# A change to a kernel

A Trainium2 kernel in Tile. Each change is traced through the code before it is run; then its result is given, and at the end why.

## The inputs

From the reference program:

~~~python
D_MODEL = 1024
BATCH = 1
SEQ = 512
DEPTH = 2
N_MIXERS = 2
N_A = (DEPTH + 1) // 2
N_B = DEPTH // 2
HG_HEAD_DIM = 128
HG_HEADS = D_MODEL // HG_HEAD_DIM
HG_DIM = HG_HEADS * HG_HEAD_DIM
HG_CHUNK = 64
D_INNER = 2 * D_MODEL
SSM_HEAD_DIM = 64
SSM_HEADS = D_INNER // SSM_HEAD_DIM
SSM_GROUPS = 8
SSM_HPG = SSM_HEADS // SSM_GROUPS
SSM_STATE = 128
SSM_CONV = 5
SSD_CHUNK = 128
GN = SSM_GROUPS * SSM_STATE
CONV_DIM = D_INNER + 2 * GN
B_PROJ = 2 * D_INNER + 2 * GN + 2 * SSM_HEADS
D_FF = ((8 * D_MODEL // 3 + 255) // 256) * 256
FFN_CONV = 3
EPS = 1e-6
kernel_name = "hgrn2_mamba2_convglu_bidir_hybrid"
_first_inputs = setup_inputs
_narrow_inputs = setup_inputs
~~~

The reference program's inputs, by name, type and shape:

~~~text
x: float32 [1, 512, 1024]
norm1_w: float32 [2, 1024]
norm2_w: float32 [2, 1024]
a_w_in: float32 [1, 1024, 5120]
a_lb_logits: float32 [3, 1024]
a_norm_w: float32 [1, 128]
a_w_out: float32 [1, 1024, 1024]
b_w_in: float32 [1, 1024, 6208]
b_conv_w: float32 [1, 5, 4096]
b_conv_b: float32 [1, 4096]
b_dt_bias: float32 [1, 2, 32]
b_a_log: float32 [1, 2, 32]
b_d_skip: float32 [1, 32]
b_norm_w: float32 [1, 2048]
b_w_out: float32 [1, 2048, 1024]
ffn_w_in: float32 [2, 1024, 5632]
ffn_conv_w: float32 [2, 3, 2816]
ffn_conv_b: float32 [2, 2816]
ffn_w_out: float32 [2, 2816, 1024]
final_norm_w: float32 [1024]
~~~

## The kernel

This version passes the check below. Parts that the changes do not touch are left out, as marked.

~~~python
from collections import deque
from contextlib import ExitStack
from itertools import chain
import concourse.bass as bass
import concourse.tile as tile
from concourse import mybir
from concourse._compat import with_exitstack
from concourse.masks import make_identity
F32 = mybir.dt.float32
F32R = mybir.dt.float32r
I32 = mybir.dt.int32
U8 = mybir.dt.uint8
AF = mybir.ActivationFunctionType
ALU = mybir.AluOpType
PSUM = bass.MemoryType.PSUM
DRAM = bass.MemoryType.DRAM
P = 128
Q = 32
T = 512
NB = T // P
D = 1024
ND = D // P
EPS = 1e-6
HGH = 8
DI = 2048
NG = 8
NH = 32
DFF = 2816
NFF = DFF // P
FHALF = (12, 10)
PAIRS = (66, 138, 214, 291)
LEVELS = (0, 5, 18, 32, 45)
ENDS = ((50, 55, 61, 67), (56, 61, 67, 74))
MAMBA = [(c[0], int(c[1:])) for c in "p0 z0 p1 z1 p2 w2 o1 p3 o2 p4 w4 o1 p5 o2 p6 w6 p7 o10".split()]
STEPS = (33, 44, 45, 53, 56, 60, 64, 70, 89)
LATE = {0: 21, 1: 1, 2: 4, 3: 4, 4: 2, 5: 3, 6: 3}
DTCOL = 64
SZ = 4
ARTANH = (0.11619523831039165, 0.1085165786592581, 0.14296291676788242, 0.19999850679099573, 0.33333333668798704)
def fl(t):
    return t.rearrange("p a b -> p (a b)")
def view(ap, offset, dims):
    return bass.AP(tensor=ap.tensor, offset=ap.offset + offset, ap=[ap.ap[0], *dims])
@with_exitstack
def tile_trunk(ctx: ExitStack, tc: tile.TileContext, x, norm1_w, norm2_w, a_w_in, a_lb_logits, a_norm_w, a_w_out,
# ... lines 46 to 48 left out
    V, A, G, PE = nc.vector, nc.scalar, nc.gpsimd, nc.tensor
    cst = ctx.enter_context(tc.tile_pool(name="cst", bufs=1))
    wp = ctx.enter_context(tc.tile_pool(name="wp", bufs=2))
    ps = ctx.enter_context(tc.tile_pool(name="ps", bufs=3, space=PSUM))
    dram = ctx.enter_context(tc.tile_pool(name="dram", bufs=1, space=DRAM))
    def proj_ps():
        return ps.tile([P, T], F32, tag="pp", name="pp", bufs=3)
    def misc_ps():
        return ps.tile([P, T], F32, tag="pm", name="pm", bufs=5)
    ident = cst.tile([P, P], F32, name="ident")
    make_identity(nc, ident)
    ones_r = cst.tile([P, P], F32R, name="ones")
    A.activation(ones_r, ident, AF.Copy, scale=0.0, bias=1.0)
    ones = ones_r.bitcast(F32)
    nhalf = cst.tile([P, NB], F32, name="nhalf")
    A.activation(nhalf, ones[:, 0:NB], AF.Copy, scale=-0.5)
    h = [cst.tile([P, T], F32, name=f"h{d}") for d in range(ND)]
    uhi = [cst.tile([P, T], F32R, name=f"uhi{d}") for d in range(ND)]
    ulo = [cst.tile([P, T], F32R, name=f"ulo{d}") for d in range(ND)]
    rbc = cst.tile([P, T], F32, name="rbc")
    ssum = cst.tile([P, T], F32, name="ssum")
    rtok = cst.tile([P, NB], F32, name="rtok")
    masks = {}
    colp = cst.tile([P, 4, P], F32, name="colp")
    coln = cst.tile([P, 16], F32, name="coln")
    dtbias = cst.tile([P, 1], F32, name="dtbias")
    nega = cst.tile([P, 1], F32, name="nega")
    lb = cst.tile([P, 8], F32, name="lb")
    olb = cst.tile([P, 8], F32, name="olb")
    W_N1 = (4, 0)
    def col(w, i):
        return (coln if w[0] == 4 else colp[:, w[0], :])[:, w[1] + i:w[1] + i + 1]
    def pv(p):
        return p.rearrange("p (a b) -> p a b", b=P)
    def bmask(m):
        return m.unsqueeze(1).to_broadcast([P, NB, m.shape[1]])
    plan, ready = deque(), deque()
    def want(key, parts, nk):
        n = 4 if sum(x.shape[1] for x in parts) <= 256 else 2
        for k0 in range(0, nk, n):
            plan.append((key, [x[k0 * P:min(nk, k0 + n) * P] for x in parts]))
    def want_out(key, w_out, k0, nk):
        for c in range(4):
            want((key, c), [w_out[k0 * P:(k0 + nk) * P, c * 256:(c + 1) * 256]], nk)
    def load(parts):
        nk, c = parts[0].shape[0] // P, sum(x.shape[1] for x in parts)
        raw = wp.tile([P, 2, 512] if c > 256 else [P, 4, 256], F32, tag="raw", name="raw", bufs=3)
        c0 = 0
        for src in parts:
            n = src.shape[1]
            nc.sync.dma_start(raw[:, :nk, c0:c0 + n], src.rearrange("(k p) c -> p k c", p=P))
            c0 += n
        return raw, nk, c0
    def halves(raw, nk, c0):
        shape = [P, 2, 512] if c0 > 256 else [P, 4, 256]
        hi = wp.tile(shape, F32R, tag="whi", name="whi", bufs=4)
        lo = wp.tile(shape, F32R, tag="wlo", name="wlo", bufs=4)
        r = raw[:, :nk, :c0]
        A.copy(hi[:, :nk, :c0], r)
        V.tensor_tensor(lo[:, :nk, :c0], r, hi[:, :nk, :c0].bitcast(F32), ALU.subtract)
        return hi, lo
    def fetch(n):
        while plan and len(ready) < n:
            k, parts = plan.popleft()
            ready.append((k, halves(*load(parts))))
    def take(key, ahead=2):
        got = []
        while (ready or plan) and (ready[0][0] if ready else plan[0][0]) == key:
            if not ready:
                k, parts = plan.popleft()
                ready.append((k, halves(*load(parts))))
            got.append(ready.popleft()[1])
        assert got, key
        fetch(ahead)
        def part(i, k, c0, n=P):
            return got[k // 4][i][:, k % 4, c0:c0 + n]
        return part
    def next_piece(key):
        if not ready:
            fetch(1)
        k, got = ready.popleft()
        assert k == key, (k, key)
        fetch(2)
        return got
    def mm3(dst, lhi, llo, rhi, rlo, start, stop):
        PE.matmul(dst, lhi, rhi, start=start, stop=False)
        PE.matmul(dst, lhi, rlo, start=False, stop=False)
        PE.matmul(dst, llo, rhi, start=False, stop=stop)
    def proj_ch(p, w, c0):
        yield from proj_chs([(p, w, c0)])
    def proj_chs(ps):
        for k in range(ND):
            for p, w, c0 in ps:
                mm3(p, w(0, k, c0), w(1, k, c0), uhi[k], ulo[k], k == 0, k == ND - 1)
            if k % 2:
                yield 2 * len(ps)
    def proj_tok(p, w, blks):
        for i, b in enumerate(blks):
            bs = slice(b * P, b * P + P)
            for k in range(ND):
                mm3(p[:, i * 256:(i + 1) * 256], uhi[k][:, bs], ulo[k][:, bs], w(0, k, 0, 256), w(1, k, 0, 256),
                    k == 0, k == ND - 1)
                if k % 4 == 3:
                    yield 2
    def weave(fill, jobs, t=0):
        todo = sorted(((t, i) for i, (_, times) in enumerate(jobs) for t in times), reverse=True)
        for c in fill:
            t += c
            while todo and todo[-1][0] <= t:
                next(jobs[todo.pop()[1]][0], None)
        while todo:
            next(jobs[todo.pop()[1]][0], None)
    def run(g):
        for _ in g:
            pass
    def prep(d, w, tmp):
        split(d, w, h[d])
        squares(d, tmp)
    def split(d, w, src):
        A.activation(uhi[d], src, AF.Copy, scale=col(w, d))
        V.scalar_tensor_tensor(ulo[d], src, col(w, d), uhi[d].bitcast(F32), ALU.mult, ALU.subtract)
    def squares(d, tmp):
        if d == 0:
            A.activation(ssum, h[d], AF.Square)
        else:
            sq = tmp.tile([P, T], F32, tag="pr", name="sq", bufs=2)
            A.activation(sq, h[d], AF.Square)
            V.tensor_tensor(ssum, ssum, sq, ALU.add)
    def sums():
        pst = misc_ps()
        for b in range(NB):
            for j in range(0, P, Q):
                PE.matmul(pst[j:j + Q, b:b + 1], ssum[:, b * P + j:b * P + j + Q], ones[:, 0:1], start=True, stop=True)
        return pst
    def stats(tmp):
        pst = sums()
        ms = tmp.tile([P, NB], F32, tag="ms", name="ms", bufs=2)
        V.tensor_scalar(ms, pst[:, 0:NB], 1.0 / D, EPS, ALU.mult, ALU.add)
        G.tensor_tensor(rtok, ms, nhalf, ALU.pow)
    def diagonals(tmp):
        hi, lo = (tmp.tile([P, T], F32R, tag="pr", name=n, bufs=2) for n in ("dhi", "dlo"))
        for b in range(NB):
            bs, r = slice(b * P, (b + 1) * P), rtok[:, b:b + 1]
            V.tensor_scalar(hi[:, bs], ident, r, None, ALU.mult)
            V.scalar_tensor_tensor(lo[:, bs], ident, r, hi[:, bs].bitcast(F32), ALU.mult, ALU.subtract)
        return hi, lo
    def spread(dg):
        pb = misc_ps()
        for n, d in enumerate(dg):
            PE.matmul(pb, ones_r, d, start=n == 0, stop=n == 1)
        A.copy(rbc, pb)
    def scales(tmp):
        stats(tmp)
        dg = diagonals(tmp)
        yield
        spread(dg)
        yield
    def out_proj(key, yhi, ylo, after):
        nk = len(yhi)
        for c in range(4):
            w = take((key, c))
            for i in range(2):
                d = 2 * c + i
                p = proj_ps()
                for k in range(nk):
                    mm3(p, w(0, k, i * P), w(1, k, i * P), yhi[k], ylo[k], k == 0, k == nk - 1)
                    if k % 2:
                        yield 2
                V.tensor_tensor(h[d], h[d], p, ALU.add)
                if after is not None:
                    after(d)
    w_in = a_w_in[0]
    for j in range(HGH // 2):
        for i in range(5):
            want(("a", j, i), [w_in[:, 1024 * i + 256 * j:1024 * i + 256 * (j + 1)]], ND)
    want_out("ao0", a_w_out[0], 0, 6)
    want_out("ao1", a_w_out[0], 6, 2)
    def want_ffn(l):
        w_in, f = ffn_w_in[l], 0
        for n in FHALF:
            for f0 in range(f, f + n, 2):
                want((l, "g", f0), [w_in[:, f0 * P:f0 * P + 256]], ND)
                want((l, "v", f0), [w_in[:, DFF + f0 * P:DFF + f0 * P + 256]], ND)
            want_out((l, f), ffn_w_out[l], f, n)
            f += n
    want_ffn(0)
    w_in = b_w_in[0]
    nout = 0
    for step in MAMBA:
        g = step[1]
        if step[0] == "p":
            want(("bc", g), [w_in[:, 4096 + P * g:4096 + P * (g + 1)], w_in[:, 5120 + P * g:5120 + P * (g + 1)]], ND)
            if g == 0:
                want("dt", [w_in[:, 6144:6208]] * 2, ND)
            want(("x", g), [w_in[:, 2048 + 256 * g:2048 + 256 * (g + 1)]], ND)
        elif step[0] in "zw":
            want(("z", g), [w_in[:, 256 * g:256 * (g + (1 if step[0] == "z" else 2))]], ND)
        else:
            for n in range(g):
                k, c = min(nout // 4 * 2, 6), nout % 4
                k1 = min(k + 2, 7)
                want((("bo", k), c), [b_w_out[0][2 * k * P:2 * k1 * P, c * 256:(c + 1) * 256]], 2 * (k1 - k))
                nout += 1
    assert nout == 16
    want_out(("bo", 7), b_w_out[0], 14, 2)
    want_ffn(1)
    xp_ctx = ExitStack()
    ip = xp_ctx.enter_context(tc.tile_pool(name="inp", bufs=1, reuse_waits="tile"))
    xt = ip.tile([P, 4, NB, 256], F32, name="xt")
    rows = ip.tile([P, 4, P], F32, name="rows")
    n1 = ip.tile([16, P], F32, name="n1")
    nc.scalar.dma_start(n1, norm1_w.rearrange("l (d p) -> (l d) p", p=P))
    def load_x(c):
        nc.sync.dma_start(xt[:, c], x[0, :, c * 256:(c + 1) * 256].rearrange("(b p) f -> p b f", p=P))
    def rowload(g, r, src):
        n = src.shape[0]
        nc.sync.dma_start(rows[r:r + n, g, :], src)
        return (g, r)
    parts = [plan.popleft()[1] for _ in range(4)]
    raws = [None] * 4
    raws[0] = load(parts[0])
    load_x(0)
    load_x(1)
    raws[2] = load(parts[2])
    load_x(2)
    load_x(3)
    raws[1] = load(parts[1])
    W_LB = rowload(0, 24, a_lb_logits.rearrange("l (d p) -> (l d) p", p=P))
    W_N2 = rowload(0, 0, norm2_w.rearrange("l (d p) -> (l d) p", p=P))
    W_FN = rowload(0, 16, final_norm_w.rearrange("(d p) -> d p", p=P))
    W_AN = rowload(0, 48, a_norm_w)
    W_BN = rowload(0, 49, b_norm_w.rearrange("l (d p) -> (l d) p", p=P))
    W_CB = rowload(0, 65, b_conv_b.rearrange("l (d p) -> (l d) p", p=P))
# ... lines 282 to 285 left out
    W_FW = [rowload(2, 32, fw[0]), rowload(3, 0, fw[1])]
    W_FB = rowload(3, 66, ffn_conv_b.rearrange("l (d p) -> (l d) p", p=P))
    for r in (0, 64):
        nc.sync.dma_start(dtbias[r:r + 64], b_dt_bias[0].rearrange("a (b c) -> (a b) c", c=1))
        nc.sync.dma_start(nega[r:r + 64], b_a_log[0].rearrange("a (b c) -> (a b) c", c=1))
    raws[3] = load(parts[3])
    def convcol(tap, i):
        return colp[:, 1 + tap // 4, (tap % 4) * 32 + i:(tap % 4) * 32 + i + 1]
    def first_masks():
        si = ip.tile([P, P], I32, name="si")
        ti = ip.tile([P, P], I32, name="ti")
        G.iota(si, pattern=[[0, P]], base=0, channel_multiplier=1)
        G.iota(ti, pattern=[[1, P]], base=0, channel_multiplier=0)
        xf = ip.tile([P, Q], F32, name="xf")
        ge = ip.tile([P, Q], F32, name="ge")
# ... lines 301 to 305 left out
        masks[0] = cst.tile([P, Q], U8, name="m0")
        V.tensor_scalar(masks[0], xf, 0.0, None, ALU.is_equal)
        for m in (2, 4, 8, 16):
            masks[m] = cst.tile([P, Q], U8, name=f"m{m}")
            V.tensor_scalar(ge, xf, float(m), None, ALU.is_ge)
            V.scalar_tensor_tensor(masks[m], xf, float(2 * m), ge, ALU.is_lt, ALU.mult)
    def params():
# ... lines 313 to 317 left out
        lmx = ip.tile([P, 8], F32, name="lmx")
        lex = ip.tile([P, 3, 8], F32, name="lex")
        lsm = ip.tile([P, 8], F32, name="lsm")
# ... lines 321 to 334 left out
    def come(*ds):
        for d in ds:
            px[d] = misc_ps()
            for b in range(NB):
                PE.transpose(px[d][:, b * P:(b + 1) * P], xt[:, d // 2, b, (d % 2) * P:(d % 2 + 1) * P], ident)
    def stay(*ds):
        for d in ds:
            V.tensor_copy(h[d], px[d])
    first = [proj_ps(), proj_ps(), proj_ps(), misc_ps()]
    def first_products(t, k0, nk, w):
        for k in range(k0, k0 + nk):
            for i in range(2):
                ws = slice(i * P, (i + 1) * P)
                mm3(first[2 * t + i], w[0][:, k % 4, ws], w[1][:, k % 4, ws], uhi[k], ulo[k], k == 0, k == ND - 1)
    mU = cst.tile([P, P], U8, name="mU")
    with tc.manual_schedule(engines={mybir.EngineType.PE, mybir.EngineType.DVE, mybir.EngineType.Activation}):
        pt = misc_ps()
# ... lines 352 to 383 left out
        sq = ip.tile([P, 4, 256], F32, name="sq")
        sqs = ip.tile([P, NB], F32, name="sqs")
# ... lines 386 to 390 left out
        ms = ip.tile([P, NB], F32, name="ms")
# ... lines 392 to 404 left out
    def hgrn2():
        st = ExitStack()
        pool = st.enter_context(tc.tile_pool(name="hg", bufs=1, reuse_waits="tile"))
        yhi = [pool.tile([P, T], F32R, name=f"yhi{i}") for i in range(HGH)]
        ylo = [pool.tile([P, T], F32R, name=f"ylo{i}") for i in range(HGH)]
        def t2k(tag, bufs, name=None):
            return pool.tile([P, T], F32, tag=tag, name=name or tag, bufs=bufs)
        heads = {}
        def proj_pair(j):
# ... lines 414 to 416 left out
            for i in range(2):
# ... lines 418 to 428 left out
                F.append(pool.tile([P, 2, T], F32, tag="F", name="F", bufs=2))
            def gate(i, dr, w, p=None):
                if p is None:
                    p = proj_ps()
                    yield from proj_ch(p, w, i * P)
                t = t2k("pr", 2)
                V.tensor_tensor(t, p, rbc, ALU.mult)
                A.activation(t, t, AF.Sigmoid)
                hd = 2 * j + i
                V.tensor_scalar(F[i][:, dr, :], t, olb[:, hd:hd + 1], lb[:, hd:hd + 1], ALU.mult, ALU.add)
# ... lines 439 to 445 left out
            v = pool.tile([P, NB, 256], F32, tag="v", name="v", bufs=2)
# ... lines 447 to 465 left out
        def mix(hd):
            q, F, v, g = heads[hd]
            i = hd % 2
            KF, QB, QF, KB = range(4)
            kq = pool.tile([P, 4, T], F32, tag="kq", name="kq", bufs=2)
# ... lines 471 to 475 left out
            atd = pool.tile([P, NB, Q], F32, tag="atd", name="atd", bufs=2)
            def strips(lhs, rhs, p):
                for b in range(NB):
                    for j in range(0, P, Q):
                        PE.matmul(p[j:j + Q, b * Q:(b + 1) * Q], lhs(b * P + j), rhs(b * P + j), start=True, stop=True)
            def pq(p):
                return p.rearrange("p (a b) -> p a b", b=Q)
            def keys(m):
                km = t2k("km", 4)
                A.copy(km.rearrange("p (a b c) -> p a b c", b=2, c=m),
                       view(kq, 0, [[2 * m, T // (2 * m)], [3 * T + m, 2], [1, m]]))
                return lambda o: km[:, o:o + Q]
            def queries(m):
                qm = t2k("qm", 2)
                A.copy(qm.rearrange("p (a b c) -> p a b c", b=2, c=m),
                       view(kq, T, [[2 * m, T // (2 * m)], [T + m, 2], [1, m]]))
                return lambda o: qm[:, o:o + Q]
            def widen(tot, m):
                n2, w = T // (2 * m), T // m
                def tv(half):
                    return view(tot, half, [[w, 2], [2, n2], [0, m]])
                qk2 = view(kq, QF * T + m, [[T, 2], [2 * m, n2], [1, m]])
                kq1 = view(kq, 0, [[T, 2], [2 * m, n2], [1, m]])
                V.tensor_tensor(qk2, qk2, tv(0), ALU.mult)
                V.tensor_tensor(kq1, kq1, tv(1), ALU.mult)
                nt = pool.tile([P, 2, n2], F32, tag=f"tot{m}", name=f"tot{m}", bufs=2 if m > 2 else 1)
                V.tensor_tensor(nt, view(tot, 0, [[w, 2], [2, n2]]), view(tot, 1, [[w, 2], [2, n2]]), ALU.mult)
                return nt
# ... lines 504 to 548 left out
            for a, bl in zip((KF, KB), blocks):
# ... lines 550 to 552 left out
                kt.append(pool.tile([P, 3 * P], F32, tag="kt", name="kt", bufs=2))
# ... lines 554 to 556 left out
            for dr, bl in enumerate(blocks):
# ... lines 558 to 561 left out
                sd = pool.tile([P, 3, P], F32, tag="sd", name="sd", bufs=2)
# ... lines 563 to 577 left out
            ss = pool.tile([P, NB], F32, tag="ss", name="ss", bufs=2)
# ... lines 579 to 581 left out
            rs = pool.tile([P, NB], F32, tag="rs", name="rs", bufs=2)
# ... lines 583 to 594 left out
        def fill():
            for j in range(HGH // 2):
                yield from proj_pair(j)
            yield from out_proj("ao0", yhi[:6], ylo[:6], None)
        def both(a, b):
            for _ in LEVELS:
                next(a)
                next(b)
                yield
# ... lines 604 to 612 left out
    def ffn(l, last):
        st = ExitStack()
        ypool = st.enter_context(tc.tile_pool(name="fy", bufs=1, reuse_waits="tile"))
        pool = st.enter_context(tc.tile_pool(name="ffn", bufs=1, reuse_waits="tile"))
        gp = [pool.tile([P, T + 2], F32, name=f"gp{i}") for i in range(2)]
# ... lines 618 to 620 left out
        def gate(f, p):
            g = gp[f % 2]
            V.tensor_tensor(g[:, 1:T + 1], p, rbc, ALU.mult)
            c = pool.tile([P, T], F32, tag="c", name="c", bufs=2)
            A.activation(c, g[:, 0:T], AF.Identity, scale=col(W_FW[l], f), bias=col(W_FB, l * NFF + f))
            for k in (1, 2):
                V.scalar_tensor_tensor(c, g[:, k:k + T], col(W_FW[l], k * NFF + f), c, ALU.mult, ALU.add)
            s = pool.tile([P, T], F32, tag="s", name="s", bufs=3)
            A.activation(s, c, AF.Silu)
            V.tensor_tensor(s, s, rbc, ALU.mult)
            return s
        def val(s, p):
            V.tensor_tensor(s, s, p, ALU.mult)
            yh = ypool.tile([P, T], F32R, tag="yh", name="yh", bufs=13)
            yl = ypool.tile([P, T], F32R, tag="yl", name="yl", bufs=13)
            A.copy(yh, s)
            V.tensor_tensor(yl, s, yh.bitcast(F32), ALU.subtract)
            return yh, yl
        def proj(w, i):
            p = proj_ps()
            run(proj_ch(p, w, i * P))
            return p
# ... lines 643 to 664 left out
    def mamba():
        st = ExitStack()
        ypool = st.enter_context(tc.tile_pool(name="my", bufs=1, reuse_waits="tile"))
        pool = st.enter_context(tc.tile_pool(name="mb", bufs=1, reuse_waits="tile"))
        NR = 2 * NH
        H = T // 2
        def t2k(tag, bufs):
            return pool.tile([P, T], F32, tag=tag, name=tag, bufs=bufs)
        col_t = pool.tile([P, NB, NR], F32, name="col_t")
        ec_t = pool.tile([P, NB, NR], F32, name="ec_t")
        dec_t = pool.tile([P, NB, NR], F32, name="dec_t")
        dt_t = pool.tile([P, NB, NR], F32, name="dt_t")
        al_b = pool.tile([P, NR, NB], F32, name="al_b")
        dsk = pool.tile([P, NH], F32, name="dsk")
        ac_d = dram.tile([NR, T], F32, name="ac_d")
        al_d = dram.tile([NR, NB], F32, name="al_d")
        nc.gpsimd.dma_start(dsk, b_d_skip.to_broadcast([P, NH]))
        xp = [pool.tile([P, T + 4], F32, name=f"xp{i}") for i in range(2)]
# ... lines 683 to 685 left out
        def conv(p, i, ch, tag, bufs):
            t = xp[i % 2]
            V.tensor_tensor(t[:, 2:T + 2], p, rbc, ALU.mult)
            c = t2k(tag, bufs)
            A.activation(c, t[:, 0:T], AF.Identity, scale=convcol(0, ch), bias=col(W_CB, ch))
            for k in range(1, 5):
                V.scalar_tensor_tensor(c, t[:, k:k + T], convcol(k, ch), c, ALU.mult, ALU.add)
            A.activation(c, c, AF.Silu)
            return c
        def r128(tag, bufs=2):
            return t2k(tag, bufs)[:, 0:H]
        def steps(x1):
            bias, na = dtbias, nega
            e, s, s2, acc = r128("sz", SZ), r128("th", 1), r128("pr"), r128("E1")
            V.tensor_scalar(x1, x1, bias, None, ALU.add)
            A.activation(e, x1, AF.Abs)
            A.activation(e, e, AF.Exp, scale=-1.0)
            V.tensor_scalar(s, e, 2.0, None, ALU.add)
            V.reciprocal(s, s)
            V.tensor_tensor(s, s, e, ALU.mult)
            V.tensor_tensor(s2, s, s, ALU.mult)
            V.tensor_scalar(acc, s2, ARTANH[0], None, ALU.mult)
            for k in ARTANH[1:]:
                V.scalar_tensor_tensor(acc, acc, k, s2, ALU.add, ALU.mult)
            V.scalar_tensor_tensor(s, acc, 1.0, s, ALU.add, ALU.mult)
            V.tensor_scalar(x1, x1, 0.0, None, ALU.max)
            dt = r128("E0", 5)
            V.scalar_tensor_tensor(dt, s, 2.0, x1, ALU.mult, ALU.add)
            la, cu = r128("R", 4), r128("R", 4)
            V.tensor_scalar(la, dt, na, None, ALU.mult)
            V.tensor_scalar(e, dt, 1e-38, None, ALU.max)
            A.activation(e, e, AF.Ln)
            al = pool.tile([P, 2], F32, name="al")
            for r0 in range(0, P, NR):
                fw, bw = slice(r0, r0 + NH), slice(r0 + NH, r0 + NR)
                for b in range(2):
                    bs = slice(b * P, (b + 1) * P)
                    V.tensor_tensor_scan(cu[fw, bs], ones[fw], la[fw, bs], 0.0, ALU.mult, ALU.add)
                    rev = [[-1, P]]
                    V.tensor_tensor_scan(view(cu[bw], b * P + P - 1, rev), ones[bw], view(la[bw], b * P + P - 1, rev),
                                         0.0, ALU.mult, ALU.add)
                V.tensor_copy(al[fw], view(cu[fw], P - 1, [[P, 2]]))
                V.tensor_copy(al[bw], view(cu[bw], 0, [[P, 2]]))
            for i in range(2):
                nc.sync.dma_start(ac_d[:, i * H:(i + 1) * H], cu[i * NR:(i + 1) * NR])
                nc.sync.dma_start(al_d[:, 2 * i:2 * i + 2], al[i * NR:(i + 1) * NR])
            nc.sync.dma_start(al_b, al_d.rearrange("(o a) b -> o a b", o=1).to_broadcast([P, NR, NB]))
            V.tensor_tensor(e, e, cu, ALU.subtract)
            yield
            for src, dst, fn in ((cu, ec_t, AF.Exp), (e, col_t, AF.Copy), (dt, dt_t, AF.Copy)):
                pt = misc_ps()
                for b in range(2):
                    PE.transpose(pt[:, b * P:(b + 1) * P], src[:, b * P:(b + 1) * P], ident)
                A.activation(dst.rearrange("p (i b) r -> p b i r", b=2),
                             pt[:, 0:T // 2].rearrange("p (b i r) -> p b i r", b=2, r=NR), fn)
            V.tensor_tensor(dec_t, col_t, al_b.rearrange("p r b -> p b r"), ALU.add)
            A.activation(fl(dec_t), fl(dec_t), AF.Exp)
            A.activation(fl(al_b), fl(al_b), AF.Exp)
        groups, Z = {}, {}
        def proj_group(g):
            wbc = take(("bc", g))
            r = []
            pbc, bc = [], ((16 + g, "sb", 1), (24 + g, "sc", 2))
            for i in range(2):
                pbc.append(proj_ps())
                if g == 0 and i == 0:
                    pd = proj_ps()
                    wd = take("dt")
                    yield from proj_chs([(pbc[0], wbc, 0), (pd, wd, 0)])
                else:
                    yield from proj_ch(pbc[i], wbc, i * P)
                if g > 0:
                    r.append(conv(pbc[i], i, *bc[i]))
            if g == 0:
                r.append(conv(pbc[0], 0, *bc[0]))
                x1 = r128("cb", 1)
                for n in range(2):
                    rs = slice(n * NR, (n + 1) * NR)
                    hs = slice(n * H, (n + 1) * H)
                    V.tensor_tensor(x1[rs], pd[rs, hs], rbc[rs, hs], ALU.mult)
                r.append(conv(pbc[1], 1, *bc[1]))
            wx = take(("x", g))
            for i in range(2):
                p = proj_ps()
                yield from proj_ch(p, wx, i * P)
                r.append(conv(p, i, 2 * g + i, "sx", 2))
                if g == 0 and i == 0:
                    step0 = steps(x1)
                    next(step0)
                    groups["steps"] = step0
            groups[g] = (*r, Z.setdefault(g, []))
        def proj_z(g):
            z = groups[g][4]
            wz = take(("z", g))
            for c in range(2):
                p = proj_ps()
                yield from proj_tok(p, wz, (2 * c, 2 * c + 1))
                z.append(t2k("sz", SZ))
                for b in range(2):
                    bs = slice(b * 256, (b + 1) * 256)
                    A.activation(z[c][:, bs], p[:, bs], AF.Silu, scale=rtok[:, 2 * c + b:2 * c + b + 1])
        def proj_zs(g):
            z = [Z.setdefault(g + i, []) for i in range(2)]
            ps = [proj_ps(), proj_ps(), misc_ps(), misc_ps()]
            for k0 in range(0, ND, 2):
                w = next_piece(("z", g))
                for b, p in enumerate(ps):
                    bs = slice(b * P, b * P + P)
                    for k in (k0, k0 + 1):
                        mm3(p, uhi[k][:, bs], ulo[k][:, bs], w[0][:, k - k0, :], w[1][:, k - k0, :],
                            k == 0, k == ND - 1)
                    yield 2
            for b, p in enumerate(ps):
                for i in range(2):
                    if b % 2 == 0:
                        z[i].append(t2k("sz", SZ))
                    A.activation(z[i][b // 2][:, b % 2 * 256:b % 2 * 256 + 256], p[:, i * 256:(i + 1) * 256], AF.Silu,
                                 scale=rtok[:, b:b + 1])
        def h4(ap):
            return ap.rearrange("p n (h e) -> p n h e", e=64)
        def mix(g):
            sb, sc, sx0, sx1, z = groups[g]
            hs = 4 * g
            b_t = pool.tile([P, NB, P], F32, tag="bt", name="bt", bufs=1)
            pt = misc_ps()
            for b in range(NB):
                PE.transpose(pt[:, b * P:(b + 1) * P], sb[:, b * P:(b + 1) * P], ident)
            A.copy(fl(b_t), pt)
            pcb = misc_ps()
            for b in range(NB):
                bs = slice(b * P, (b + 1) * P)
                PE.matmul(pcb[:, bs], sb[:, bs], sc[:, bs], start=True, stop=True)
            cb = t2k("cb", 1)
            A.copy(cb, pcb)
            yield
            x_t = pool.tile([P, NB, 256], F32, tag="xt", name="xt", bufs=1)
            for c in range(2):
                pt = misc_ps()
                for b in range(2):
                    for i, sx in enumerate((sx0, sx1)):
                        o = b * 256 + i * P
                        tb = 2 * c + b
                        PE.transpose(pt[:, o:o + P], sx[:, tb * P:(tb + 1) * P], ident)
                A.copy(fl(x_t[:, 2 * c:2 * c + 2, :]), pt)
            yield
            def hv(t, c0, n, dr):
                return t[:, c0:c0 + n, dr * NH + hs:dr * NH + hs + 4].unsqueeze(3).to_broadcast([P, n, 4, 64])
            def weights(j):
                hd = hs + j
                e2 = []
                for dr in range(2):
                    r = t2k("R", 4)
                    nc.sync.dma_start(r, ac_d[dr * NH + hd:dr * NH + hd + 1, :].to_broadcast([P, T]))
                    e = t2k(f"E{dr}", (5, 2)[dr])
                    for b in range(NB):
                        bs = slice(b * P, (b + 1) * P)
                        A.activation(e[:, bs], r[:, bs], AF.Identity, bias=col_t[:, b, dr * NH + hd:dr * NH + hd + 1])
                    e2.append(e)
                V.copy_predicated(pv(e2[1]), bmask(mU), pv(e2[0]))
                A.activation(e2[1], e2[1], AF.Exp)
                V.tensor_tensor(e2[0], e2[1], cb, ALU.mult)
                return e2[0]
            ws = []
            xds = []
            for dr in range(2):
                xd = pool.tile([P, 3, 256], F32, tag="xd", name="xd", bufs=2)
                V.tensor_tensor(h4(xd), h4(x_t[:, dr:dr + 3, :]), hv(dec_t, dr, 3, dr), ALU.mult)
                xds.append(xd)
            hin = []
            for dr in range(2):
                yield
                hi = pool.tile([P, 3, 256], F32, tag=f"hin{dr}", name="hin", bufs=1)
                pa, pb = misc_ps(), misc_ps()
                order = (0, 1, 2) if dr == 0 else (2, 1, 0)
                dsts = (pa[:, 0:256], pa[:, 256:512], pb[:, 0:256])
                for dst, c in zip(dsts, order):
                    PE.matmul(dst, b_t[:, dr + c, :], xds[dr][:, c, :], start=True, stop=True)
                for n, c in enumerate(order):
                    dst = dsts[n]
                    if n == 0:
                        A.copy(hi[:, c, :], dst)
                    else:
                        prev = order[n - 1]
                        r0 = dr * NH + hs
                        e = al_b[:, r0:r0 + 4, dr + c].unsqueeze(2).to_broadcast([P, 4, 64])
                        V.tensor_tensor(hi[:, c, :].rearrange("p (h e) -> p h e", e=64),
                                        hi[:, prev, :].rearrange("p (h e) -> p h e", e=64), e, ALU.mult)
                        V.tensor_tensor(hi[:, c, :], hi[:, c, :], dst, ALU.add)
                hin.append(hi)
                ws.append(weights(dr))
            cd = pool.tile([P, NB], F32, tag="cd", name="cd", bufs=2)
            th = t2k("th", 1)
            for b in range(NB):
                bs = slice(b * P, (b + 1) * P)
                V.scalar_tensor_tensor(th[:, bs], cb[:, bs], 1.0, ident, ALU.mult, ALU.mult, accum_out=cd[:, b:b + 1])
            dx = pool.tile([P, NB, 4], F32, tag="dx", name="dx", bufs=2)
            V.tensor_tensor(dx, dt_t[:, :, NH + hs:NH + hs + 4], cd.unsqueeze(2).to_broadcast([P, NB, 4]), ALU.mult)
            V.tensor_tensor(dx, dx, dsk[:, hs:hs + 4].unsqueeze(1).to_broadcast([P, NB, 4]), ALU.add)
            y = pool.tile([P, NB, 256], F32, tag="y", name="y", bufs=1)
            V.tensor_tensor(h4(y), h4(x_t), dx.unsqueeze(3).to_broadcast([P, NB, 4, 64]), ALU.mult)
            ws += [weights(j) for j in (2, 3)]
            for dr in range(2):
                yield
                for c0 in (0, 2):
                    cs = [c for c in range(c0, c0 + 2) if (c > 0 if dr == 0 else c < NB - 1)]
                    po = misc_ps()
                    for i, c in enumerate(cs):
                        PE.matmul(po[:, i * 256:(i + 1) * 256], sc[:, c * P:(c + 1) * P],
                                  hin[dr][:, c - 1 if dr == 0 else c, :], start=True, stop=True)
                    k = len(cs)
                    t = t2k("pr", 2)
                    tv = t.rearrange("p (n f) -> p n f", f=256)[:, 0:k, :]
                    V.tensor_tensor(h4(tv), h4(po.rearrange("p (n f) -> p n f", f=256)[:, 0:k, :]),
                                    hv(ec_t, cs[0], k, dr), ALU.mult)
                    V.tensor_tensor(y[:, cs[0]:cs[0] + k, :], y[:, cs[0]:cs[0] + k, :], tv, ALU.add)
            yield
            py = [misc_ps(), misc_ps()]
            for b in range(NB):
                for j in range(4):
                    o = (b % 2) * 256 + j * 64
                    for i in (0, 64):
                        PE.matmul(py[b // 2][i:i + 64, o:o + 64], ws[j][:, b * P + i:b * P + i + 64],
                                  x_t[:, b, j * 64:(j + 1) * 64], start=True, stop=True)
            ss = pool.tile([P, NB], F32, tag="ss", name="ss", bufs=2)
            for c in range(2):
                yv = fl(y[:, 2 * c:2 * c + 2, :])
                V.tensor_tensor(yv, yv, py[c], ALU.add)
                V.tensor_tensor(yv, yv, z[c], ALU.mult)
                for b in range(2):
                    bs = slice(b * 256, (b + 1) * 256)
                    A.activation(z[c][:, bs], yv[:, bs], AF.Square, accum_out=ss[:, 2 * c + b:2 * c + b + 1])
            V.tensor_scalar(ss, ss, 1.0 / 256, EPS, ALU.mult, ALU.add)
            rs = pool.tile([P, NB], F32, tag="rs", name="rs", bufs=2)
            G.tensor_tensor(rs, ss, nhalf, ALU.pow)
            for b in range(NB):
                A.activation(y[:, b, :], y[:, b, :], AF.Copy, scale=rs[:, b:b + 1])
            yield
            yhi, ylo = [], []
            for i in range(2):
                yhi.append(ypool.tile([P, T], F32R, tag="yh", name="yh", bufs=6))
                ylo.append(ypool.tile([P, T], F32R, tag="yl", name="yl", bufs=6))
                pt = misc_ps()
                for b in range(NB):
                    PE.transpose(pt[:, b * P:(b + 1) * P], y[:, b, i * P:(i + 1) * P], ident)
                n = col(W_BN, 2 * g + i)
                A.activation(yhi[i], pt, AF.Copy, scale=n)
                V.scalar_tensor_tensor(ylo[i], pt, n, yhi[i].bitcast(F32), ALU.mult, ALU.subtract)
            ys[g] = (yhi, ylo)
            yield
        ys = {}
        def out_part(g0, g1, after):
            return out_proj(("bo", g0), [y for g in range(g0, g1) for y in ys[g][0]],
                            [y for g in range(g0, g1) for y in ys[g][1]], after)
        def outs():
            for k in (0, 2, 4):
                yield from out_part(k, k + 2, None)
            yield from out_part(6, 7, None)
        out_work = outs()
        def fill():
            done = 0
            for kind, g in MAMBA:
                if kind == "p":
                    yield from proj_group(g)
                elif kind == "z":
                    yield from proj_z(g)
                elif kind == "w":
                    yield from proj_zs(g)
                else:
                    done += g
                    while out_at[0] < out_units(done):
                        c = next(out_work)
                        out_at[0] += c
                        yield c
            yield from out_work
        def out_units(n):
            return 8 * min(n, 12) + 4 * max(n - 12, 0)
        out_at = [0]
        def step_columns():
            run(groups["steps"])
            yield
        jobs, t, nout = [(scales(pool), [12, 18]), (step_columns(), [DTCOL])], 0, 0
        for kind, g in MAMBA:
            if kind == "p":
                if g == 0:
                    t += 8
                jobs.append((mix(g), [t + LATE.get(g, 0) + o for o in STEPS]))
                t += 32
            elif kind in "zw":
                t += 16 if kind == "z" else 32
            else:
                t += out_units(nout + g) - out_units(nout)
                nout += g
        with tc.manual_schedule(engines={mybir.EngineType.PE}):
            weave(fill(), jobs)
        run(out_part(7, 8, lambda d: prep(d, (W_N2[0], W_N2[1] + 8), pool)))
        st.close()
    def last_out(key, yhi, ylo, pool):
        o = [pool.tile([P, D], F32, tag="o", name="o", bufs=NB) for _ in range(NB)]
        wl = pool.tile([P, 256], F32, name="wl")
        nc.gpsimd.dma_start(wl, final_norm_w[D - 256:D].rearrange("(a c) -> a c", a=1).to_broadcast([P, 256]))
        nk, po, last = len(yhi), [None], 6
        ms1, ms, sqt = (pool.tile([P, NB], F32, name=n) for n in ("ms1", "msl", "sqt"))
        def finish(d, p):
            V.tensor_tensor(h[d], h[d], p, ALU.add)
            squares(d, pool)
            A.activation(h[d], h[d], AF.Copy, scale=col(W_FN, d))
            to = po[0]
            yield
            for b in range(NB):
                t = to[b][:, d * P:(d + 1) * P] if d < 4 else to[b // 2][:, b % 2 * 256 + d % 2 * P:b % 2 * 256 + d % 2 * P + P]
                PE.transpose(t, h[d][:, b * P:(b + 1) * P], ident)
            if d == 3:
                for b in range(NB):
                    A.copy(o[b][:, 0:512], to[b])
            if d == last - 1:
                for b in range(NB):
                    A.copy(o[b][:, 512:768], to[b // 2][:, b % 2 * 256:b % 2 * 256 + 256])
                pst = sums()
                V.tensor_scalar(ms1, pst[:, 0:NB], 1.0 / D, EPS, ALU.mult, ALU.add)
        def close(b, p):
            r, bs, hi = rtok[:, b:b + 1], slice(b, b + 1), o[b][:, 768:D]
            V.tensor_tensor(hi, hi, p[:, 0:256], ALU.add)
            sq = pool.tile([P, 256], F32, tag="sql", name="sql", bufs=2)
            A.activation(sq, hi, AF.Square, accum_out=sqt[:, bs])
            V.scalar_tensor_tensor(ms[:, bs], sqt[:, bs], 1.0 / D, ms1[:, bs], ALU.mult, ALU.add)
            G.tensor_tensor(r, ms[:, bs], nhalf[:, bs], ALU.pow)
            V.tensor_scalar(o[b][:, 0:512], o[b][:, 0:512], r, None, ALU.mult)
            A.activation(o[b][:, 512:768], o[b][:, 512:768], AF.Copy, scale=r)
            V.scalar_tensor_tensor(hi, hi, r, wl, ALU.mult, ALU.mult)
            for ds in (slice(0, 512), slice(512, D)):
                nc.sync.dma_start(out[0, b * P:(b + 1) * P, ds], o[b][:, ds])
        left = iter(())
        with tc.manual_schedule(engines={mybir.EngineType.PE}):
            for b0 in (0, 2):
                pt = misc_ps()
                for b in (b0, b0 + 1):
                    for i in range(2):
                        t = (b - b0) * 256 + i * P
                        PE.transpose(pt[:, t:t + P], h[last + i][:, b * P:(b + 1) * P], ident)
                for b in (b0, b0 + 1):
                    A.copy(o[b][:, 768:D], pt[:, (b - b0) * 256:(b - b0) * 256 + 256])
            for c in range(3):
                w = take((key, c))
                if c != 1:
                    po = [[misc_ps() for _ in range(NB if c == 0 else 2)]]
# ... lines 1031 to 1051 left out
_INS = ['x', 'norm1_w', 'norm2_w', 'a_w_in', 'a_lb_logits', 'a_norm_w', 'a_w_out', 'b_w_in', 'b_conv_w', 'b_conv_b',
        'b_dt_bias', 'b_a_log', 'b_d_skip', 'b_norm_w', 'b_w_out', 'ffn_w_in', 'ffn_conv_w', 'ffn_conv_b',
        'ffn_w_out', 'final_norm_w']
_OUTS = [((1, 512, 1024), 'float32')]
def kernel(**inputs):
# ... lines 1057 to 1063 left out
    for name in _INS:
        a = _np.ascontiguousarray(inputs[name])
        arrays[f"in_{name}_dram"] = a
        args.append(nc.dram_tensor(f"in_{name}_dram", a.shape, _mybir.dt.from_np(a.dtype), kind="ExternalInput").ap())
    for i, (shape, dtype) in enumerate(_OUTS):
        dt = _mybir.dt.from_np(_np.dtype(dtype))
        args.append(nc.dram_tensor(f"out_{i}_dram", shape, dt, kind="ExternalOutput").ap())
# ... lines 1071 to 1073 left out
    got = tuple(r.results[0][f"out_{i}_dram"] for i in range(len(_OUTS)))
    return got[0]
~~~

## The check

Each version is built for the chip and then run in the instruction-level simulator with its race detector on. The run must end, and the outputs must be finite and agree with the reference within bounds. A version can fail by a data race, a semaphore race, a deadlock, NaN or inf, wrong values, a read of memory that it has not written, or a refusal by the build. The simulator fills memory that was never written with NaN and refuses most reads of bytes that still belong to an earlier tile. Tile gives a tile its slot at its first write; tiles of one tag take their slots in the order in which the code first writes them, while other ready work may be reordered; a deadlock over slots is found when the kernel is built. The race detector takes semaphore waits and drains, with what follows from them, as order. Queue order serves between TensorE's matmuls and transposes, except in the row-tile case below; on another engine it does not order a compute instruction's write after an earlier compute instruction's read, whatever the distance. It also counts as data races, when nothing orders them, two engines on one PSUM bank and 32-partition quadrant, reads included; two matmuls from different row tiles of one tiling mode into one bank and quadrant; and two Pool instructions in which different Q7 cores both read or both write the same 16 partitions, the cores being counted from each operand's start partition. A wait on an engine's compute instruction covers its earlier compute instructions. Most reads of SBUF or PSUM bytes last written under another tensor's name are refused, padding included.

## Change 1, to the kernel above

~~~diff
--- before.py
+++ after.py
@@ -839,10 +839,9 @@
                     e = t2k(f"E{dr}", (5, 2)[dr])
                     for b in range(NB):
                         bs = slice(b * P, (b + 1) * P)
-                        A.activation(e[:, bs], r[:, bs], AF.Identity, bias=col_t[:, b, dr * NH + hd:dr * NH + hd + 1])
+                        A.activation(e[:, bs], r[:, bs], AF.Exp, bias=col_t[:, b, dr * NH + hd:dr * NH + hd + 1])
                     e2.append(e)
                 V.copy_predicated(pv(e2[1]), bmask(mU), pv(e2[0]))
-                A.activation(e2[1], e2[1], AF.Exp)
                 V.tensor_tensor(e2[0], e2[1], cb, ALU.mult)
                 return e2[0]
             ws = []
~~~

### Trace

1. The diff, hunk by hunk. Hunk one, first line, in `weights(j)`: the function of the per-block `A.activation(e[:, bs], r[:, bs], ...)` goes from `AF.Identity` to `AF.Exp`; bias and slices are unchanged. Tags `R` (4 slots), `E0` (5) and `E1` (2), SBUF, [128, 512] F32. Second line: `A.activation(e2[1], e2[1], AF.Exp)` after the predicated copy is removed. No pool, PSUM bank, semaphore, DMA or shape is touched.

2. Ordering around the removed line. The old chain was ScalarE writing e2[0] and e2[1], VectorE `copy_predicated` into e2[1], ScalarE Exp on e2[1], VectorE `tensor_tensor` into e2[0]. The new chain drops the third link, so the two VectorE instructions are adjacent and the second reads the bytes the first wrote. Could that read be stale? The Trainium skill's page on VectorE says the drain does not make a same-engine read-after-write safe without a semaphore. Both accesses name the tile `e2[1]`, though, and Tile tracks that dependency and emits the wait. In the other direction, `copy_predicated` reads e2[0] and `tensor_tensor` writes it, again the same tile and tracked. No race arises.

3. Slots. For j = 0 one `R` slot and one `E0` slot are taken, then for dr = 1 one `R` and one `E1`. The returned `E0` tile stays in `ws` until the matmuls; four of five are held at j = 3. `E1` is released after `tensor_tensor`, as before. First-write order of every tag is unchanged, so no new cycle over slots.

4. Legality. Exp with a [128, 1] SBUF bias already fits ScalarE: out = func(in + bias). `AF.Exp` is already used on the same tiles. Column index `dr * NH + hd` runs from 0 to 63 within NR = 64. Tile `e` is written fully by b = 0..3, so nothing unwritten is read.

5. Values where the selection keeps them. Elementwise Exp commutes with a predicated copy: before, exp(select(a, b)); after, select(exp a, exp b). The kept elements have equal values, so the product with `cb` is unchanged if every step stays finite.

6. Values where the selection discards them. `cu` is a scan of `la = dt * na` restarted per 128-token block, and `e` becomes ln(dt) - cu, transposed into `col_t`. The activation therefore forms cu[t] - cu[s] + ln dt[s] for all t and s in the block. The use as decay and `dec_t = col_t + al` imply la negative (the making of `nega` is in the left-out `params`). For dr = 0, s = 0, t = 127 the exponent is the total decay, at most ln dt. For s = 64, t = 64 it is ln dt. For s = 127, t = 0 it is the sum of |la| over 127 tokens plus ln dt: a positive number. For dr = 1 the opposite triangle is positive.

7. Can that positive exponent pass about 88.7, where fp32 Exp becomes inf? It needs a mean |la| of only about 0.7 per token. dt is a softplus of a projection over 1024 normalized features plus bias, and A = exp(a_log) differs per head. With 32 heads in two directions and four blocks, a head with A near 16 and dt near 0.05 gives 0.8 per token, about 102 in all, less about 3 for ln dt. The printed inputs do not give the draws of `b_a_log` or `b_dt_bias`, so this is probable but not proved.

8. Would such an inf vanish? `copy_predicated` replaces e2[1] where mU is set, and the other triangle of e2[0] is overwritten by `tensor_tensor`. A true select leaves no inf in the product, so the output itself stays finite. The ScalarE instruction has nevertheless written inf into `e`, and inf on the way counts as a failure where the simulator checks written values. The old order masked first and gave Exp only the nonpositive differences, at the cost of an additional pass; this order removes that protection.

9. Weighing. Slots, ordering, operands and kept values close. The open fault is overflow in the discarded triangle, met in the first `weights(0)` calls or at a head with large decay. It rests on input magnitudes and on intermediate values being checked. Forecast: inf arises on the way in the unmasked Exp; a pass would follow if the decays are gentle or only outputs are tested.

Verdict before the run: it produces NaN or inf (chance of passing: 33 in 100).

### Result

The version produced NaN or inf.

~~~text
NonfiniteError: dt.float32@R_7449_set:[[512, 128], [1, 128]]_acted has 1240 nonfinite elements, 7.568359375%
~~~

## Trying a fix

Steps 6 to 8 found it: the unmasked Exp overflows in the triangle later discarded. The message's `R` tile, acted over [[512, 128], [1, 128]], is one 128 by 128 block of `r`; 1240 of 16384 elements are 7.568359375%. The exponent needs a finite cap before Exp.

~~~diff
--- before.py
+++ after.py
@@ -840,5 +840,7 @@
                     for b in range(NB):
                         bs = slice(b * P, (b + 1) * P)
-                        A.activation(e[:, bs], r[:, bs], AF.Exp, bias=col_t[:, b, dr * NH + hd:dr * NH + hd + 1])
+                        V.tensor_scalar(r[:, bs], r[:, bs], col_t[:, b, dr * NH + hd:dr * NH + hd + 1], 80.0,
+                                        ALU.add, ALU.min)
+                        A.activation(e[:, bs], r[:, bs], AF.Exp)
                     e2.append(e)
                 V.copy_predicated(pv(e2[1]), bmask(mU), pv(e2[0]))
~~~

Capping the biased difference at 80 gives Exp at most about 5.5e34, which is finite. Kept differences lie near or below ln dt, far under 80, so their values stay. The copy then drops every capped element. `r` gains an in-place VectorE write between its DMA and ScalarE, which Tile orders; no tile or slot is added. The remaining risks are the pointer scalar beside an immediate and the altered schedule, both small. Chance of passing: 89 in 100.

The patched version passed the check.

The pass confirms that a capped argument leaves no refused value; the patched version was not run on a chip. The patch removes the overflow that the message reports and keeps the separate Exp pass removed, but gives up the bias fused into ScalarE and adds a VectorE instruction per block. "The copy then drops every capped element" is false: those in `e2[0]` are overwritten by `tensor_tensor`. That kept differences stay far under 80 rests on the left-out `params`, and which half is kept rests on the left-out making of `mU`. If both are as assumed, the cap changes only elements that no output uses, so it satisfies the finiteness check without changing the output.

## Why change 1 failed

The deciding rule comes from the message: the simulator rejects a nonfinite activation result even if it is later discarded. Before the change, `V.copy_predicated(pv(e2[1]), bmask(mU), pv(e2[0]))` came before Exp, so Exp saw only selected differences. On a chip the output should be unharmed, provided the copy is a plain select (not run).

The trace in hindsight. The forecast was right. Step 6 decided it by finding the positive exponent in the unused triangle, and step 8 by noting that Exp has already written the infinity before the select. One clause of step 4 is false: before the change `AF.Exp` in `weights` ran only on `e2[1]`, not on `e2[0]`, so it was not already used on the same tiles; the instruction is legal all the same. Step 6 is too strong in calling the sum plus ln dt a positive number outright, since that holds only where the summed |la| outweighs a negative ln dt. Step 8's "only the nonpositive differences" leaves out the ln dt added to them, which makes the argument positive on the diagonal where dt exceeds 1.

Step 7's numbers hold: 88.7 / 127 is about 0.70, and 0.8 × 127 is about 102, less about 3. Its sample head (A near 16, dt near 0.05) was a guess, and the sign of `nega` in step 6 rested on the left-out `params`. The result settles both open doubts: the decays are large enough to overflow, and intermediate activation results are checked. The patched version bears this out, since it still applies Exp before the select and differs only in how the argument is formed and capped.

To carry over. When a change moves Exp ahead of a mask or select, bound its argument over the elements that will be discarded as well, since this simulator refuses an infinity even if a later copy would drop it.
